# A change to a kernel

A Trainium2 kernel in raw Bass. Each change is traced through the code before it is run; then its result is given, and at the end why.

## The inputs

From the reference program:

~~~python
D_MODEL = 1024
BATCH = 1
SEQ = 256
DEPTH = 1
HG_HEADS = 4
HG_DK = 128
HG_DV = 128
HG_KEY_WIDTH = HG_HEADS * HG_DK
HG_WIDTH = HG_HEADS * HG_DV
HG_CHUNK = 64
MB_HEADS = 8
MB_DH = 64
MB_WIDTH = MB_HEADS * MB_DH
MB_BLOCK = 256
MB_TOPK = 3
MB_QCHUNK = 16
REL_BUCKETS = 32
REL_MAX_DIST = 128
N_GROUPS = 4
EXPERTS_PER_GROUP = 8
N_EXPERTS = N_GROUPS * EXPERTS_PER_GROUP
TOP_K = 2
EXPERT_HIDDEN = 512
MOE_BLOCK = 128
DN_ALPHA = (2.0 * DEPTH) ** 0.25
DN_BETA = (8.0 * DEPTH) ** -0.25
NORM_EPS = 1e-5
IN_SIZES = (HG_KEY_WIDTH, HG_KEY_WIDTH, HG_WIDTH, HG_WIDTH, MB_WIDTH, MB_WIDTH, MB_WIDTH, D_MODEL, D_MODEL)
IN_COLS = sum(IN_SIZES)
DEPTH_2 = 2
FOX_HEADS = 8
FOX_HEAD_DIM = 64
DIFF_HEADS = 4
DIFF_HEAD_DIM = 64
DIFF_V_DIM = 2 * DIFF_HEAD_DIM
FOX_WIDTH = FOX_HEADS * FOX_HEAD_DIM
DIFF_WIDTH = DIFF_HEADS * DIFF_V_DIM
MIX_WIDTH = FOX_WIDTH + DIFF_WIDTH
D_FF = 2816
Q_BLOCK = 128
ROPE_THETA = 10000.0
FFN_RES_WEIGHT = 0.5
IN_COLS_2 = int(sum(IN_SPLITS))
def setup_inputs(seed=0):
    out = dict(first_inputs(seed))
    for name, value in second_inputs(seed + 1).items():
        if name != "x":
            out[name + "_2"] = value
    return out
def setup_inputs(seed=0):
    import zlib
    import numpy as np
    out = dict(_drawn_inputs(seed))
    spreads = {}
    factors = {'lb_logits': 3.875,
     'hg_norm_g': 2.798,
     'rel_bias': 3.114,
     'b_group': 4.058,
     'b_expert': 4.35,
     'ffn1_norm_2': 4.287,
     'lambda_q1_2': 4.528,
     'diff_subln_2': 17.005,
     'ffn2_norm_2': 5.815,
     'final_norm_2': 7.493,
     'mix_norm_2': 2.973,
     'lambda_q2_2': 3.714,
     'lambda_k2_2': 3.305}
    for name, (base, spread) in spreads.items():
        noise = np.random.default_rng([zlib.crc32(name.encode()), seed]).standard_normal(out[name].shape)
        drawn = base * np.exp(spread * noise) if base else spread * noise
        out[name] = __import__('jax').numpy.asarray(drawn.astype(out[name].dtype))
    for name, factor in factors.items():
        out[name] = (out[name] * factor).astype(out[name].dtype)
    return out
~~~

## The kernel

This version passes the check below. Parts that the changes do not touch are left out, as marked.

~~~python
import math
from contextlib import ExitStack
import numpy as np
import concourse.bass as bass
from concourse import mybir
F32 = mybir.dt.float32
F32R = mybir.dt.float32r
I32 = mybir.dt.int32
ALU = mybir.AluOpType
ACT = mybir.ActivationFunctionType
AX = mybir.AxisListType
P = 128
T = 256
TT = T // P
D = 1024
KB = D // P
# ... lines 17 to 19 left out
MB_HEADS = 8
DH = 64
BUCKETS = 32
# ... lines 23 to 25 left out
EXPERTS = GROUPS * PER_GROUP
ROUTED = GROUPS + EXPERTS
TOP_K = 2
# ... lines 29 to 34 left out
PER_SLOT = 24
SLOT = PER_SLOT * P
RING = 8
PLACES = (6, 7, 0, 1, 5)
HI_BUFS = 3
PART_A = 16
FIRST_RAW = 4
VCOLS = 256
V_SLOTS = 4
T_BLOCKS = 36
# ... lines 45 to 50 stand in the diff
WITH_FORGET = MIX_ORDER.index("v2")
FORGET_BANKS = (6, 7)
HEADS_AT = ("d0", "d1", "d2", "d3", "f0", "f1", "f2", "f3")
VALUES_AT = ("v2", "v3", "v0", "v1")
PARTNERS_AFTER = {1: (0, 1), 3: (2,), 4: (3,)}
# ... lines 56 to 62 left out
LAYER_AT = FIRST_SLOTS + MOE_SLOTS
WINDOWS = T // WIN
GROUP = P // WIN
ASSIGNED = T * TOP_K
# ... lines 67 to 69 left out
LOCAL = T
SEEN = (slice(0, P), slice(P, 3 * P))
CONSTS = {"ident": P, "ones": P, "tri": P, "tri_strict": P, "band": SUB * SUB,
          "blk": P // SUB, "one_row": 2 * WIN - 1, "rev_group": GROUPS, "rev_expert": EXPERTS, "bucket": T,
# ... lines 74 to 80 left out
    at, out = 0, {}
# ... lines 82 to 96 left out
    return u % 4 if u < 8 else u % 2
def slot_of_block(i):
    n = i // 3
    return n if n < V_FIRST else n + V_SLOTS
def quarter_at(n):
# ... lines 102 to 114 stand in the diff
FIRST_SPLIT = FIRST_SLOTS + 2 * (THIRDS - 1)
FIRST_H = KB + PAIRS + 2 + KB
class Chain:
    def __init__(self, eng, sem):
        self.eng, self.sem, self.n = eng, sem, 0
# ... lines 120 to 133 left out
def program(nc, x_in, first_w, moe_w, layer_w, consts_in, late_in, iota_in, params_in, rows_in, b_v_in, out):
    ctx = ExitStack()
    with ctx:
        def sb(name, shape, dt=F32):
            return ctx.enter_context(nc.sbuf_tensor(name, shape, dt))
        def overlaid(name, shape, before, parts, after):
            with nc.sbuf_tensor(name, shape, F32) as first:
                pass
            if before:
                sb(f"{name}_before", [P, before])
# ... lines 144 to 146 left out
            return first, *later
        sems = {}
        def S(name):
            if name not in sems:
                sems[name] = ctx.enter_context(nc.semaphore(name))
            return sems[name]
# ... lines 153 to 160 left out
        ring, lo_first, w_hi, lo_last = overlaid("ring", [P, RING, SLOT], 0, {
# ... lines 162 to 170 left out
        meta = sb("meta", [1, 2 * EXPERTS], I32)
# ... lines 172 to 184 left out
        area, hi_front, skip_front, lo_front, hi_back, lo_back, _, h_split, hid_own = overlaid(
# ... lines 186 to 214 left out
        AREA_SLOTS = EXPERT_SLOTS * SLOT
        iota, picked = area[:, AREA_SLOTS:AREA_SLOTS + WINDOWS * P], area[:, AREA_SLOTS + WINDOWS * P:AREA_SLOTS + 10 * P]\
# ... lines 217 to 220 left out
        two = {n: after_sums[:, 4 * T + i * P:4 * T + (i + 1) * P] for i, n in enumerate(("sg", "hid", "hid_t"))}
        pick = after_sums[:, 6 * T:6 * T + TT * WIN].rearrange("p (j n) -> p j n", j=TT)
# ... lines 223 to 233 left out
        forget_masks = (h_t[:, 0:6, :].rearrange("p n t -> p (n t)").rearrange("p (h k) -> p h k", k=3 * P),
                        area[:, AREA - 6 * T:AREA].rearrange("p (h k) -> p h k", k=3 * P))
        gate_pair = three["ffn"].rearrange("p (n s) t -> p n s t", n=2)
        pair_t = (probs_t[:, :, :, :].rearrange("p u j t -> p u (j t)"),
                  three["ffn"].rearrange("p (u j) t -> p u (j t)", u=2))
        scratch = nc.dram_tensor("bias_rows_dram", [8, 2 * T], F32, kind="Internal").ap()
        forget_rows = nc.dram_tensor("forget_rows_dram", [8, T], F32, kind="Internal").ap()
# ... lines 241 to 247 stand in the diff
        def wide_hi(k):
            return lo_last[:, 0, (8 + k) * T:(9 + k) * T] if k < 4 else h_hi[:, k - 4, :]
        def wide_lo(k):
            return lo_last[:, 0, k * T:(k + 1) * T]
# ... lines 252 to 255 left out
        def first_raw(n):
            return ring[:, PLACES[n % FIRST_RAW], :]
        def first_lo(n):
            place = PLACES[n % FIRST_RAW]
# ... lines 260 to 264 left out
        def first_slot_used(eng, n):
            if n < AB_AT:
                eng.wait_ge(S("slot_used"), n + 1)
            elif n < AB_AT + 2:
                eng.wait_ge(S("ab_done"), 3 * (n - AB_AT + 1))
            elif n % 2 == AB_AT % 2:
# ... lines 271 to 278 left out
        def first_width(n):
            return V_SLOTS * KB // 2 * P if V_FIRST <= n < V_FIRST + V_SLOTS else KB * P if n == FIRST_SLOTS - 1 else SLOT
# ... lines 281 to 354 left out
        def slot_width(q):
            n = q % LAYER_SLOTS
            if is_ffn(q):
                n = n if n < MIX_AT else n - FFN2_AT
                return SLOT if n < GU_SLOTS - 1 else PART_A * P if n == GU_SLOTS - 1 else CHUNKS * P
# ... lines 360 to 362 left out
        def lo_of(q):
            place = PLACES[q % len(PLACES)]
# ... lines 365 to 367 left out
        def a_part(q):
            n = q % LAYER_SLOTS
            odd = has_b(q) and (n if n < MIX_AT else n - FFN2_AT) % 2
            return slice(0, KB * P if odd else PART_A * P if has_b(q) else slot_width(q))
        def b_part(q):
            return slice(a_part(q).stop, SLOT)
        EXPERT_SLOT_USED = ("expert_slot0_used", "expert_slot1_used", "expert_slot2_used", "down_done")
# ... lines 375 to 386 stand in the diff
        seen = probs[:, :, :, :].rearrange("p u j t -> p u (j t)")[:, :, 0:3 * P]
        seen_t = probs_t[:, :, :, :].rearrange("p u j t -> p u (j t)")[:, :, 0:3 * P]
# ... lines 389 to 396 stand in the diff
            for n in range(FIRST_SLOTS):
                if n == 0:
                    for i, landed in enumerate(third_landed):
                        cols = slice(THIRD * i, THIRD * (i + 1))
                        sp.dma_start(first_raw(0)[:, cols], first_w[0][:, cols]).then_inc(landed, 16)
                    sp.dma_start(params[:], params_in).then_inc(S("params_loaded"), 16)
                    continue
                if n == 2:
                    sp.dma_start(rows[:], rows_in).then_inc(S("tables_loaded"), 16)
                    sp.dma_start(consts[:], consts_in).then_inc(S("tables_loaded"), 16)
                if n >= FIRST_RAW:
                    first_slot_used(sp, n - FIRST_RAW)
                sp.dma_start(first_raw(n), first_w[n]).then_inc(layer_full[n % FIRST_RAW], 16)
                if n == V_FIRST:
                    everywhere = bass.AP(tensor=b_v_in.tensor, offset=0, ap=[[0, P], [1, V_SLOTS * VCOLS]])
                    sp.dma_start(b_v, everywhere).then_inc(S("tables_loaded"), 16)
# ... lines 413 to 439 stand in the diff
            settled(sp)
            for q in range(LAYERS * LAYER_SLOTS):
                at = q % len(PLACES)
                if q == len(PLACES) - 1:
                    sp.wait_ge(S("moe_done"), 1)
                elif q >= len(PLACES):
                    slot_consumed(sp, q - len(PLACES))
                cols = slice(0, slot_width(q))
                sp.dma_start(ring[:, PLACES[at], cols], layer_w[q][:, cols]).then_inc(layer_full[at], 16)
                layer, n = divmod(q - len(PLACES), LAYER_SLOTS)
                for i in PARTNERS_AFTER.get(n - MIX_AT, ()):
                    pair = slice(2 * i, 2 * i + 2)
                    sp.wait_ge(S("qk_read"), PAIRED * layer + i + 1)
                    for b in range(P // 32):
                        to, of = slice(32 * b, 32 * b + 32), slice(32 * (b ^ 1), 32 * (b ^ 1) + 32)
                        sp.dma_start(partner[to, pair, :], qk[of, pair, :]).then_inc(partner_landed[i % 2], 16)
                if layer >= 0 and n - MIX_AT == SPREAD_AFTER:
                    sp.wait_ge(S("ncum_ready"), layer + 1)
                    sp.dma_start(forget_rows, ncum[0:8, :]).then_inc(S("ncum_stored"), 16)
                    sp.wait_ge(S("ncum_stored"), 16 * (layer + 1))
                    sp.wait_ge(S("rope_done"), 4 * (layer + 1))
                    for i in range(2):
                        src = bass.AP(tensor=forget_rows.tensor, offset=4 * i * T, ap=[[0, P], [T, 4], [1, T]])
                        sp.dma_start(forget_masks[i][:, :, P:3 * P], src).then_inc(S(f"forget_landed{i}"), 16)
            for p in range(PAIRS):
                pair = slice(2 * p, 2 * p + 2)
                sp.wait_ge(S("h_made"), p + 1)
                sp.dma_start(out[:, pair, :], h_t[:, pair, :]).then_inc(S("stored"), 16)
            sp.wait_ge(S("stored"), 16 * PAIRS)
        @block.gpsimd
        def _(pool):
# ... lines 471 to 477 left out
            pool.dma_start(copies, bass.AP(tensor=scratch.tensor, offset=0, ap=[[0, P], [1, rows_of]]))\
                .then_inc(S("bias_moved"), 16)
            pool.wait_ge(S("bias_moved"), 2 * 16)
            src = bass.AP(tensor=copies.tensor, offset=P - 1, ap=[[rows_of - 1, P], [2 * T, MB_HEADS], [1, LOCAL]])
            pool.dma_start(bias, src).then_inc(S("bias_moved"), 16)
# ... lines 483 to 490 left out
            def normalised(layer, n):
                pool.wait_ge(S("pair_recip_ready"), 8 * layer + n + 1)
                first = 2 * (n % 2)
# ... lines 494 to 509 left out
            def scaled(layer, f):
                for c in range(CHUNKS):
                    n = CHUNKS * (2 * layer + f) + c
                    pool.wait_ge(S("gate_scaled"), n + 1)
                    up = gate_pair[:, n % 2, 1, :]
                    pool.tensor_tensor(up, up, stat[:, 3, :], ALU.mult).then_inc(S("up_scaled"), 1)
# ... lines 516 to 528 left out
            for p in range(PAIRS):
                pair = slice(2 * p, 2 * p + 2)
# ... lines 531 to 548 left out
        def _(pe):
            def half(bank, i, parts=P):
# ... lines 551 to 557 left out
            def second_norm_sums():
                for p in range(PAIRS):
                    pe.wait_ge(S("x_updates"), PAIRS + p + 1)
                    for k in (2 * p, 2 * p + 1):
                        last = pe.matmul(half(0, 0), ones, x_t[:, k, :], start=k == 0, stop=k == KB - 1)
                last.then_inc(S("sum_ready"), 1)
# ... lines 564 to 569 left out
                for i in range(2):
                    pe.wait_ge(S("folded"), 3 + i)
                    for k in (4 + 2 * i, 5 + 2 * i):
                        for j in range(TT):
                            last = pe.matmul(ps[1][:, j:j + 1], h_t[:, k, j * P:(j + 1) * P], ones[:, 0:1],
                                             start=i == j == 0 and k == 4, stop=k == KB - 1, skip_group_check=True)
                last.then_inc(S("sum_ready"), 1)
# ... lines 577 to 591 left out
            def score(n):
# ... lines 593 to 596 left out
                for j in range(TT):
                    for unit in range(2):
                        rows_of = slice(DH * unit, DH * (unit + 1))
                        last = pe.matmul(ps[2 + unit][:, SEEN[j]], mq[rows_of, n, j * P:(j + 1) * P],
                                         mk[rows_of, n, 0:(j + 1) * P], start=True, stop=True)
                last.then_inc(S("score_done"), 1)
            def turn(n):
# ... lines 604 to 606 left out
                for unit in range(2):
                    for i in range(3):
                        last = pe.transpose(ps[6 + unit][:, i * P:(i + 1) * P],
                                            seen[:, 2 * (n % 2) + unit, i * P:(i + 1) * P], ident)
                last.then_inc(S("turned"), 1)
            def values(n):
# ... lines 613 to 618 left out
                for i in range(TT):
                    for unit in range(2):
                        at = 512 + (2 * n + unit) * DH
                        last = pe.matmul(ps[5][DH * unit:DH * (unit + 1), i * P:T], vtok[:, i, at:at + DH],
                                         seen_t[:, unit, i * T:(i + 1) * T - i * P], start=i == 0, stop=i == TT - 1,
                                         skip_group_check=True)
                last.then_inc(S("o_ready"), 1)
            pe.wait_ge(S("x_loaded"), 16)
            def diagonal(d):
                pe.wait_ge(S("band_p_ready"), d + 1)
                for h in range(HG_HEADS):
                    last = pe.matmul(ps[4][WIN * h:WIN * (h + 1), 0:T], const("one_row")[:, WIN - 1 - d:2 * WIN - 1 - d],
                                     band_p[:, d % 2, h, :], start=d == 0, stop=d == SUB - 1)
                last.then_inc(S("band_done"), 1)
            def turn_band():
                pe.wait_ge(S("band_rows_ready"), 1)
                for j in range(TT):
                    last = pe.transpose(ps[4][:, j * P:(j + 1) * P], band_rows[:, j * P:(j + 1) * P], ident)
                last.then_inc(S("band_turned"), 1)
            def level(m):
# ... lines 639 to 644 left out
                for h in range(HG_HEADS):
                    if m == 3:
                        last = pe.matmul(ps[7][:, h * P:(h + 1) * P], k_hg[:, h, 0:P], q_hg[:, h, P:T],
                                         start=True, stop=True)
                    for j in range(TT if m < 3 else 0):
                        late_t = q_hg[:, h, j * P:(j + 1) * P].rearrange("p (c two l) -> p c two l", two=2, l=n)[:, :, 1, :]
                        at = (2 * h + j) * (P // 2)
                        last = pe.matmul(ps[(2, 3, 6)[m]][:, at:at + P // 2].rearrange("p (c l) -> p c l", l=n),
                                         k_hg[:, h, j * P:(j + 1) * P], late_t, start=True, stop=True)
                last.then_inc(S("level_done"), 1)
            def hg_out():
# ... lines 656 to 658 left out
                for h in range(HG_HEADS):
# ... lines 660 to 662 left out
                    last = pe.matmul(ps[bank][:, h % 2 * T + P:(h % 2 + 1) * T], vtok[:, 1, h * P:(h + 1) * P],
                                     hg_scores[:, h, 2, :], start=False, stop=True, skip_group_check=True)
                last.then_inc(S("hg_o_ready"), 1)
            def hg_sums():
                pe.wait_ge(S("hg_sq_ready"), 1)
                for n in range(HG_HEADS * TT):
                    last = pe.matmul(ps[3][:, n:n + 1], sq[:, n // 2, n % 2 * P:(n % 2 + 1) * P], ones[:, 0:1],
                                     start=True, stop=True)
                last.then_inc(S("hg_sum_ready"), 1)
            def hg_factors():
                pe.wait_ge(S("factor_ready"), 1)
                for n in range(HG_HEADS * TT):
                    last = pe.matmul(ps[6 + n // 4][:, n % 4 * P:(n % 4 + 1) * P],
                                     diff_stat[:, n:n + 1].to_broadcast([P, P]), ident, start=True, stop=True)
                last.then_inc(S("factor_spread"), 1)
# ... lines 678 to 810 left out
            for j in range(2, KB):
# ... lines 812 to 815 left out
                for k in range(KB):
                    last = out_block(j, k)
                if j % 2:
                    last.then_inc(S("wide_done"), 1)
                elif j == 6:
                    last.then_inc(S("slot_used"), 1)
# ... lines 822 to 829 left out
            pe.matmul(half(0, 0), ones, x_t[:, KB - 1, :], start=False, stop=True).then_inc(S("sum_ready"), 1)
# ... lines 831 to 855 left out
            for j in range(TT):
                for k in range(KB):
                    last = pe.transpose(ps[4 + 2 * j + k // 4][:, k % 4 * P:(k % 4 + 1) * P],
                                        h_t[:, k, j * P:(j + 1) * P], ident)
            last.then_inc(S("x_tok_done"), 1)
# ... lines 861 to 878 left out
            def combine(start, told=None):
                for side in range(2):
                    for g in range(GROUP):
                        rows_of = slice(WIN * g, WIN * (g + 1))
                        m = pe.matmul(half(4 + g, side), y[rows_of, side, :], share_t[rows_of, :],
# ... lines 884 to 893 stand in the diff
            pe.wait_ge(S("combine_zero"), 1)
# ... lines 895 to 905 stand in the diff
                    settled(pe)
                    for j in range(TT):
                        for g in range(GROUP):
                            m = pe.matmul(ps[2][WIN * g:WIN * (g + 1), 0:T], pick[:, j, :],
                                          x_tok[:, j, T * g:T * (g + 1)], start=j == 0, stop=j == TT - 1)
                    m.then_inc(S("picked_done"), 1)
                    pe.wait_ge(S("picked_ready"), before + w + 1)
                    settled(pe)
                    for side in range(2):
                        m = pe.transpose(ps[1][:, P * (1 + side):P * (2 + side)], picked[:, side, :], ident)
                    m.then_inc(S("picked_turned"), 1)
# ... lines 917 to 923 stand in the diff
                                          start=k == 0, stop=k == KB - 1)
                        if k == 2:
                            m.then_inc(S("expert_slot0_used"), 1)
                        elif k == 5:
                            m.then_inc(S("expert_slot1_used"), 1)
                    m.then_inc(S("up_done"), 1)
                    pe.wait_ge(S("y_ready"), before + w + 1)
# ... lines 931 to 934 left out
                    m.then_inc(S("share_turned"), 1)
                    pe.wait_ge(S("hid_ready"), before + w + 1)
                    settled(pe)
                    pe.transpose(ps[1][:, 0:P], two["hid"], ident).then_inc(S("hid_turned"), 1)
# ... lines 939 to 945 stand in the diff
                                          start=k == 0, stop=k == 3)
                        if k == 0:
                            m.then_inc(S("expert_slot2_used"), 1)
                    m.then_inc(S("down_done"), 1)
            with pe.Fori(0, ROUNDS) as turn:
# ... lines 951 to 957 stand in the diff
            def norm_sum(value):
                pe.wait_ge(S("sq_summed"), value - 1)
                pe.matmul(half(norm_bank(value), 0), ones, sq[:, 0, :], start=True, stop=True).then_inc(S("sum_ready"), 1)
            def weight_product(out_ap, q, at, b_hi, b_lo, start, stop, **flags):
                return product(out_ap, hi_of(q)[:, at:at + P], lo_of(q)[:, at:at + P], b_hi, b_lo,
# ... lines 963 to 975 left out
            def swiglu(layer, f):
# ... lines 977 to 980 left out
                def gate_up(c):
# ... lines 982 to 984 left out
                    elif value > 1 and first_bank == norm_bank(value):
                        pe.wait_ge(S("var_ready"), 3 + value)
                    elif value == 1 and first_bank == 4:
# ... lines 988 to 1010 left out
                def down(j):
# ... lines 1012 to 1030 left out
            def mixer(layer):
# ... lines 1032 to 1038 left out
                def project(u):
# ... lines 1040 to 1046 left out
                    for part, k in sorted(order, key=lambda n: n[1]) if u == 0 else order:
# ... lines 1048 to 1051 left out
                        first = part == k == 0 if u == 0 else k == 0
# ... lines 1053 to 1095 left out
                def turn(n):
# ... lines 1097 to 1201 left out
        def _(act):
# ... lines 1203 to 1206 left out
            def squares(waited, value):
                for p in range(PAIRS):
                    act.wait_ge(S(waited), PAIRS * (value - 1) + p + 1)
                    settled(act)
                    pair = slice(2 * p, 2 * p + 2)
                    act.activation(sq[:, pair, :], x_t[:, pair, :], ACT.Square).then_inc(S("sq_ready"), 1)
# ... lines 1213 to 1227 left out
            def split_hi(n):
                act.wait_ge(layer_full[n % FIRST_RAW], 16 * (n // FIRST_RAW + 1))
                if n >= HI_BUFS:
                    first_slot_used(act, n - HI_BUFS)
                if n < 2:
                    for i in range(THIRDS):
                        if n == 0:
                            act.wait_ge(third_landed[i], 16)
# ... lines 1236 to 1250 left out
            def copy_levels():
                act.wait_ge(S("level_done"), 4)
                act.wait_ge(S("intra_ready"), 1)
                for m in range(3):
                    n = SUB << m
                    src = ps[(2, 3, 6)[m]][:, :].rearrange("p (h j c l) -> p h j c l", h=4, j=TT, l=n)
# ... lines 1257 to 1267 left out
            def evacuate(u):
# ... lines 1269 to 1274 left out
                for side in range(2):
                    b = BLOCK_ORDER[i + side]
                    src, by = ps[bank][:, side * T:(side + 1) * T], param("b_in", b)
# ... lines 1278 to 1298 left out
            def hg_hi(i):
                act.wait_ge(S("hg_normed"), i + 1)
                pair = slice(2 * i, 2 * i + 2)
                act.copy(hi_front[:, pair, :], h_t[:, pair, :]).then_inc(S("h_hi_ready"), 1)
# ... lines 1303 to 1392 left out
            with act.Fori(0, EXPERTS) as e:
                packed = act.value_load(meta[0:1, bass.ds(e, 1)], min_val=1,
                                        max_val=16 * (EXPERTS + ASSIGNED // WIN) + WINDOWS)
                before, passes = packed // 16, packed % 16
                with act.Fori(0, passes) as w:
                    act.wait_ge(S("picked_done"), before + w + 1)
                    settled(act)
                    act.copy(picked, ps[2][:, 0:T].rearrange("p (s n) -> p s n", s=2)).then_inc(S("picked_ready"), 1)
                    act.wait_ge(S("up_done"), before + w + 1)
                    settled(act)
                    act.activation(two["sg"], ps[0][:, 0:P], ACT.Silu).then_inc(S("moe_silu"), 1)
                    act.wait_ge(S("share_turned"), before + w + 1)
                    settled(act)
                    act.copy(share_t, ps[2][:, T:2 * T]).then_inc(S("share_t_ready"), 1)
                    act.wait_ge(S("down_done"), before + w + 1)
                    settled(act)
                    act.copy(y, ps[3][:, 0:T].rearrange("p (s n) -> p s n", s=2)).then_inc(S("y_ready"), 1)
            act.copy(lbs[:, 0:1], lbs[:, 4:5]).then_inc(S("moe_done"), 1)
            def hi_a(q):
                if q >= LAYERS * LAYER_SLOTS:
                    return
                act.wait_ge(layer_full[q % len(PLACES)], 16 * (LAYER_FULL[q % len(PLACES)] + q // len(PLACES) + 1))
                if q >= HI_BUFS:
                    slot_consumed(act, q - HI_BUFS)
                cols = a_part(q)
                act.copy(hi_of(q)[:, cols], ring[:, PLACES[q % len(PLACES)], cols]).then_inc(S("hi_a_ready"), 1)
            def hi_b(q):
                if has_b(q) and q < LAYERS * LAYER_SLOTS:
                    cols = b_part(q)
                    act.copy(hi_of(q)[:, cols], ring[:, PLACES[q % len(PLACES)], cols]).then_inc(S("hi_b_ready"), 1)
# ... lines 1423 to 1428 left out
            def square(p):
                pair = slice(2 * p, 2 * p + 2)
                act.activation(sq[:, pair, :], x_t[:, pair, :], ACT.Square).then_inc(S("sq_ready"), 1)
# ... lines 1432 to 1512 left out
            def mixer(layer):
                at = LAYER_SLOTS * layer + MIX_AT
                value = 3 * layer + 2
                def evacuate(u):
# ... lines 1517 to 1519 left out
                    for j in range(TT):
                        src = ps[FORGET_BANKS[j]][:, 0:VCOLS] if u == WITH_FORGET else \
# ... lines 1522 to 1544 left out
                def diff_root(i):
                    pair = h_t[:, 2 * i:2 * i + 2, :]
# ... lines 1547 to 1625 left out
        def _(dve):
# ... lines 1627 to 1631 left out
            def scores_in(n):
# ... lines 1633 to 1636 left out
                first = 2 * (n % 2)
# ... lines 1638 to 1647 left out
            def reciprocals(n):
                dve.wait_ge(S("exp_ready"), n + 1)
                first = 2 * (n % 2)
# ... lines 1651 to 1701 left out
            def rms_factor(value):
                dve.wait_ge(S("sum_ready"), 4 + value)
                ts(stat[:, 1, :], half_of(norm_bank(value)), 1.0 / D, EPS, ALU.mult, ALU.add).then_inc(S("var_ready"), 1)
# ... lines 1705 to 1739 left out
            def factor_of_tokens(bank, sums, n):
                dve.wait_ge(S("sum_ready"), sums)
                ts(r_tok[:], ps[bank][:, 0:TT], 1.0 / D, EPS, ALU.mult, ALU.add).then_inc(S("var_ready"), 1)
# ... lines 1743 to 1747 left out
            def second_norm():
# ... lines 1749 to 1751 left out
                for p in range(PAIRS):
                    pair = x_t[:, 2 * p:2 * p + 2, :]
                    stt(pair, over(ps[0][:, 0:T], 2), -1.0 / D, pair, ALU.mult, ALU.add).then_inc(S("centred"), 1)
# ... lines 1755 to 1760 left out
                ts(r_tok[:], ps[1][:, 0:TT], 1.0 / D, EPS, ALU.mult, ALU.add).then_inc(S("var_ready"), 1)
# ... lines 1762 to 1783 left out
            def residual_scaled(p):
                pair = x_t[:, 2 * p:2 * p + 2, :]
                tt(pair, pair, over(stat[:, 2, :], 2), ALU.mult).then_inc(S("scaled"), 1)
# ... lines 1787 to 1891 left out
            def hg_norm(i):
# ... lines 1893 to 1896 left out
                tt(h_t[:, pair, :], grow[:, pair, :], halves(6 + i), ALU.mult).then_inc(S("hg_normed"), 1)
# ... lines 1898 to 2001 left out
            for p in range(PAIRS):
                pair = x_t[:, 2 * p:2 * p + 2, :]
                stt(pair, over(ps[0][:, 0:T], 2), -1.0 / D, pair, ALU.mult, ALU.add).then_inc(S("centred"), 1)
# ... lines 2005 to 2014 left out
            ts(r_tok[:], ps[1][:, 0:TT], 1.0 / D, EPS, ALU.mult, ALU.add).then_inc(S("var_ready"), 1)
# ... lines 2016 to 2081 left out
            dve.tensor_copy(meta[0:1, 0:EXPERTS], packed_f).then_inc(S("meta_ready"), 1)
            dve.wait_ge(S("iota_loaded"), 16)
            dve.wait_ge(S("meta_ready"), 1)
            with dve.Fori(0, EXPERTS) as e:
                packed = dve.value_load(meta[0:1, bass.ds(e, 1)], min_val=1,
                                        max_val=16 * (EXPERTS + ASSIGNED // WIN) + WINDOWS)
                before, passes_r = packed // 16, packed % 16
                with dve.Fori(0, passes_r) as w:
                    first = nc.s_assert_within(w * P, 0, (WINDOWS - 1) * P,
# ... lines 2091 to 2100 left out
                    dve.wait_ge(S("picked_turned"), before + w + 1)
# ... lines 2102 to 2106 left out
                    dve.wait_ge(S("moe_silu"), before + w + 1)
                    settled(dve)
                    tt(two["hid"], two["sg"], ps[0][:, P:2 * P], ALU.mult).then_inc(S("hid_ready"), 1)
                    dve.wait_ge(S("hid_turned"), before + w + 1)
# ... lines 2111 to 2121 left out
            def swiglu(layer, f):
# ... lines 2123 to 2131 left out
                for c in range(CHUNKS):
# ... lines 2133 to 2135 left out
                    both, sg, hid = gate_pair[:, n % 2], gate_pair[:, n % 2, 0, :], gate_pair[:, n % 2, 1, :]
                    tt(both, bank[:, first_bank:first_bank + 2, 0:T], both, ALU.add).then_inc(S("halves_summed"), 1)
# ... lines 2138 to 2174 left out
            def mixer(layer):
# ... lines 2176 to 2182 left out
                def rope(i):
                    dve.wait_ge(partner_landed[i % 2], 4 * 16 * (2 * layer + i // 2 + 1))
                    pair, other = qk[:, 2 * i:2 * i + 2, :], partner[:, 2 * i:2 * i + 2, :]
                    own.mark(tt(other, other, over(late("sin"), 2), ALU.mult))
                    own(tt(pair, pair, over(late("cos"), 2), ALU.mult))
                    tt(pair, pair, other, ALU.add).then_inc(S("rope_done"), 1)
                def forget_mask(n):
                    i, first = (n - 4) // 2, n % 2 * 2
# ... lines 2191 to 2196 left out
                def scores_in(n):
# ... lines 2198 to 2202 left out
                    first = 2 * (n % 2)
# ... lines 2204 to 2215 left out
                def reciprocals(n):
                    dve.wait_ge(S("pair_exp_ready"), PAIRED * layer + n + 1)
                    first = 2 * (n % 2)
# ... lines 2219 to 2232 left out
                def diff_reciprocal(i):
                    dve.wait_ge(S("od_std_ready"), 2 * layer + i + 1)
                    pair = h_t[:, 2 * i:2 * i + 2, :]
                    own(dve.reciprocal(pair, pair))
                def diff_norm(i):
                    pair = slice(2 * i, 2 * i + 2)
# ... lines 2239 to 2342 left out
            for p in range(PAIRS):
                pair = h_t[:, 2 * p:2 * p + 2, :]
                tt(pair, pair, over(ps[0][:, T:2 * T], 2), ALU.mult).then_inc(S("h_made"), 1)
def constant_tables():
# ... lines 2347 to 2349 left out
    half = BUCKETS // 2
# ... lines 2351 to 2358 left out
    tables = {
# ... lines 2360 to 2366 left out
        "full": np.tile(WIN * np.arange(1, WINDOWS) + 0.5, (P, 1)),
        "lam_init": np.tile(np.array([[v, 1.0 - v] for v in init]).reshape(1, -1), (P, 1)),
    }
    inv = (1.0 / (np.float32(10000.0) ** (np.arange(0, DH, 2, dtype=np.float32) / np.float32(DH)))).astype(np.float32)
    angle = np.concatenate([t.astype(np.float32)[:, None] * inv[None, :]] * 2, axis=1)
# ... lines 2372 to 2375 left out
    iota = np.tile((1 + WIN * np.arange(WINDOWS)[:, None, None] + np.arange(WIN)[None, None, :]
                    + np.zeros((1, GROUP, 1))).reshape(1, WINDOWS * P), (P, 1))
    pack = lambda names, of: np.concatenate([np.asarray(of[n], np.float32) for n in names], axis=1)
    return pack(CONSTS, tables), pack(("cos", "sin", "causal"), late), iota.astype(np.float32)
def sub_blocks(w):
    k, n = w.shape
    return w.reshape(k // P, P, n // P, P).transpose(1, 2, 0, 3)
def flat(*parts):
    return np.concatenate([p.reshape(P, -1) for p in parts], axis=1)
def slots(a, n):
    full = np.zeros((P, n * SLOT), np.float32)
    full[:, :a.shape[1]] = a
    return full.reshape(P, n, SLOT).transpose(1, 0, 2)
def token_major(w):
    out = []
    for v in range(w.shape[1] // VCOLS):
        part = w[:, v * VCOLS:(v + 1) * VCOLS].reshape(KB, P, VCOLS).transpose(1, 0, 2)
        out.append(slots(flat(part), 1))
    return np.concatenate(out)
def columns(v):
    return v.reshape(-1, P).T
FORGET = slice(3 * MB_HEADS * DH, 3 * MB_HEADS * DH + 8)
def layouts(i):
    w, b = i["w_in"][0], i["b_in"][0]
    at = {}
    first = 0
    for name, n in (("q", 512), ("f", 512), ("v", 512), ("g", 512), ("mq", 512), ("mk", 512), ("mv", 512),
                    ("ga", 1024), ("gb", 1024)):
        at[name] = slice(first, first + n)
        first += n
    early, later = ("q", "f", "g"), ("mq", "mk", "ga", "gb")
    blocks = slots(flat(*[sub_blocks(w[:, at[n]]) for n in ("q", "f", "mq", "mk", "g", "ga", "gb")]), T_BLOCKS // 3)
    value_slots = token_major(np.concatenate([w[:, at["v"]], w[:, at["mv"]]], axis=1))
    ab = np.concatenate([sub_blocks(i["w_proj_a"][0]), sub_blocks(i["w_proj_b"][0])], axis=2)
    router = np.concatenate([i["w_group"][0], i["w_expert"][0]], axis=1).reshape(KB, P, ROUTED).transpose(1, 0, 2)
# ... lines 2411 to 2421 stand in the diff
        for first, name in ((0, "ffn1"), (FFN2_AT, "ffn2")):
            gu, down = i[f"{name}_w_gate_up_2"][n], i[f"{name}_w_down_2"][n]
            gate_up = np.stack([sub_blocks(gu[:, :D_FF]), sub_blocks(gu[:, D_FF:])], axis=2)
            layer_w[at_n + first:at_n + first + GU_SLOTS] = slots(flat(gate_up), GU_SLOTS)
            by_block = down.reshape(CHUNKS, P, KB, P).transpose(1, 2, 0, 3)
            for j in range(KB):
                layer_w[at_n + first + GU_SLOTS + j] = slots(flat(by_block[:, j]), 1)[0]
# ... lines 2429 to 2432 left out
        w_out = i["w_out_2"][n].reshape(KB, P, D)
        m = at_n + MIX_AT
        for u, (what, j) in enumerate(MIX_ORDER):
            j = int(j)
            if u == WITH_FORGET:
                both = np.concatenate([dv[:, (j - 2) * VCOLS:(j - 1) * VCOLS], w2[:, FORGET]], axis=1)
                layer_w[m + u] = slots(flat(both.reshape(KB, P, VCOLS + 8).transpose(1, 0, 2)), 1)[0]
                continue
            layer_w[m + u] = v[j] if what == "v" else slots(flat(heads[what][0][:, j], heads[what][1][:, j]), 1)[0]
        for j, ks in enumerate(((4, 5), (6, 7), (0, 1), (2, 3))):
            layer_w[m + LAYER_UNITS + j] = slots(flat(*[w_out[k] for k in ks]), 1)[0]
    b_in = np.concatenate([columns(b[at[n]]) for n in early + later], axis=1)
    rel = np.zeros((P, MB_HEADS), np.float32)
    rel[:BUCKETS] = i["rel_bias"]
    per_layer = []
    for n in range(LAYERS):
        lam = np.zeros((P, 4), np.float32)
        for c, name in enumerate(("lambda_q1_2", "lambda_k1_2", "lambda_q2_2", "lambda_k2_2")):
# ... lines 2451 to 2459 left out
    x = i["x"][0].T.reshape(KB, P, T).transpose(1, 0, 2)
    consts, late, iota = constant_tables()
    late = np.concatenate([late] + [np.tile(i["forget_bias_2"].reshape(1, -1), (P, 1))], axis=1)
    return {"x": x, "first_w": first_w, "moe_w": moe_w, "layer_w": layer_w, "consts": consts, "late": late,
# ... lines 2464 to 2476 left out
~~~

## The check

Each version is built for the chip and then run in the instruction-level simulator with its race detector on. The run must end, and the outputs must be finite and agree with the reference within bounds. A version can fail by a data race, a semaphore race, a deadlock, NaN or inf, wrong values, a read of memory that it has not written, or a refusal by the build. The simulator fills memory that was never written with NaN and refuses most reads of bytes that still belong to an earlier tile. The race detector takes semaphore waits and drains, with what follows from them, as order. Queue order serves between TensorE's matmuls and transposes, except in the row-tile case below; on another engine it does not order a compute instruction's write after an earlier compute instruction's read, whatever the distance. It also counts as data races, when nothing orders them, two engines on one PSUM bank and 32-partition quadrant, reads included; two matmuls from different row tiles of one tiling mode into one bank and quadrant; and two Pool instructions in which different Q7 cores both read or both write the same 16 partitions, the cores being counted from each operand's start partition. A wait on an engine's compute instruction covers its earlier compute instructions. Most reads of SBUF or PSUM bytes last written under another tensor's name are refused, padding included.

## Change 1, to the kernel above

~~~diff
--- before.py
+++ after.py
@@ -45,6 +45,7 @@
 FIRST_SLOTS = 16 + 6
 EXPERT_SLOTS = 4
 MOE_SLOTS = EXPERTS * EXPERT_SLOTS
+EXPERT_PAIRS = EXPERT_SLOTS // 2
 WIN = 32
 PAIRED = 8
 MIX_ORDER = ("d0", "d1", "v2", "d2", "d3", "f0", "f1", "v3", "f2", "f3", "v0", "v1")
@@ -102,13 +103,12 @@
     return 4 + n // 4, n % 4
 BAND_AT = [quarter_at(n) for n in (4, 5, 9, 10, 13, 15, 16, 18, 19, 24, 25, 28, 31, 32, 35, 36)]
 AB_AT, OUT_AT = 16, 64
-MOE_RING = (0, 1, 6, 7, 5, 3, 4, 2)
+MOE_RING = (0, 1, 6, 7, 2, 3, 4, 5)
 EXPERT_SETS = 3
-AREA_FULL = (0, 2, 1, 3)
 ROUNDS = EXPERTS // EXPERT_SETS
 LAST_EXPERTS = EXPERTS % EXPERT_SETS
 FIRST_FULL = [len(range(i, FIRST_SLOTS, FIRST_RAW)) if i < FIRST_RAW else 1 for i in range(len(PLACES))]
-LAYER_FULL = [n + (ROUNDS if i < EXPERT_SLOTS else 0) for i, n in enumerate(FIRST_FULL)]
+LAYER_FULL = [n + (i < EXPERT_SLOTS) for i, n in enumerate(FIRST_FULL)]
 THIRDS = 3
 FIRST_UNREAD = 8
 THIRD = SLOT // THIRDS
@@ -241,7 +241,6 @@
         copies = nc.dram_tensor("bias_copies_dram", [P, MB_HEADS * 2 * T], F32, kind="Internal").ap()
         bank = ctx.enter_context(nc.psum_tensor("bank", [P, 8, 512], F32))
         ps = [bank[:, i, :] for i in range(8)]
-        ring_full = [S(f"ring_full{i}") for i in range(RING)]
         partner_landed = [S("even_partner_landed"), S("odd_partner_landed")]
         def gate_rows(b):
             return one["gates"][:, b, :] if b < 8 else one["gates_mid"][:, b - 8, :] if b < 12 else f_hg[:, b - 12, :]
@@ -375,12 +374,16 @@
         def settled(eng):
             eng.sem_inc(S("waits_passed"), 1)
         layer_full = [S(f"layer_full{i}") for i in range(len(PLACES))]
-        moe_full = ring_full + [layer_full[i] for i in AREA_FULL]
-        third_landed = layer_full[0], layer_full[4], ring_full[RING - 1]
+        pair_full = [S(f"pair_full{i}") for i in range(EXPERT_SETS * EXPERT_PAIRS)]
+        last_full = layer_full[0:EXPERT_SLOTS]
+        third_landed = layer_full[0], layer_full[4], S("last_third_landed")
         def moe_slot(m):
             return ring[:, MOE_RING[m], :] if m < RING else area[:, (m - RING) * SLOT:(m - RING + 1) * SLOT]
-        def moe_fills(m):
-            return 16 * FIRST_FULL[AREA_FULL[m - RING]] if m >= RING else 16 * (m == RING - 1)
+        def moe_pair(i):
+            if 2 * i < RING:
+                first = MOE_RING[2 * i]
+                return ring[:, first:first + 2, :].rearrange("p a n -> p (a n)")
+            return area[:, (2 * i - RING) * SLOT:(2 * i + 2 - RING) * SLOT]
         diff_stat = ffs[:, 3, 0, :]
         first_bias = negb_tile[:, 4:12]
         ones, ident = const("ones"), const("ident")
@@ -389,8 +392,9 @@
         block = ctx.enter_context(nc.Block())
         @block.sync
         def _(sp):
-            def fill(m, src):
-                sp.dma_start(moe_slot(m), src).then_inc(moe_full[m], 16)
+            def fill(m):
+                half = slice(m % 2 * SLOT, (m % 2 + 1) * SLOT)
+                sp.dma_start(moe_slot(m), moe_w[m // 2][:, half]).then_inc(pair_full[m // 2], 16)
             def slot_of(w, at):
                 return w[bass.ds(at, 1)].rearrange("a p n -> (a p) n")
             sp.dma_start(x_t[:], x_in).then_inc(S("x_loaded"), 16)
@@ -413,27 +417,40 @@
             sp.wait_ge(S("mixed_ready"), KB)
             sp.wait_ge(S("hi_a_ready"), first_split(FIRST_SLOTS - 2))
             for m in (RING, RING + 1, RING + 3):
-                fill(m, moe_w[m])
+                fill(m)
             for m, n in ((0, 18), (1, 19), (5, 19), (2, 20), (6, 20), (4, 21), (7, 21)):
                 first_slot_used(sp, n)
-                fill(m, moe_w[m])
-            fill(RING + 2, moe_w[RING + 2])
+                fill(m)
+            fill(RING + 2)
             sp.wait_ge(S("logits_done"), 2)
-            fill(3, moe_w[3])
+            fill(3)
             sp.wait_ge(S("meta_ready"), 1)
+            def passes_until(done):
+                return sp.value_load(meta[0:1, bass.ds(EXPERTS + done + 1, 1)], min_val=1,
+                                     max_val=EXPERTS + ASSIGNED // WIN)
             def refill(done, held, source):
-                before = sp.value_load(meta[0:1, bass.ds(EXPERTS + done + 1, 1)], min_val=1,
-                                       max_val=EXPERTS + ASSIGNED // WIN)
+                before = passes_until(done)
+                for i in range(EXPERT_PAIRS):
+                    sp.wait_ge(S(EXPERT_SLOT_USED[2 * i + 1]), before)
+                    pair = EXPERT_PAIRS * held + i
+                    sp.dma_start(moe_pair(pair), source(i)).then_inc(pair_full[pair], 16)
+            def refill_last(done, held):
+                before = passes_until(done)
                 for i in range(EXPERT_SLOTS):
                     sp.wait_ge(S(EXPERT_SLOT_USED[i]), before)
-                    fill(EXPERT_SLOTS * held + i, source(i))
+                    m = EXPERT_SLOTS * (EXPERTS - 1) + i
+                    half = slice(m % 2 * SLOT, (m % 2 + 1) * SLOT)
+                    sp.dma_start(moe_slot(EXPERT_SLOTS * held + i), moe_w[m // 2][:, half]).then_inc(last_full[i], 16)
             with sp.Fori(0, ROUNDS - 1) as turn:
                 for held in range(EXPERT_SETS):
                     done = EXPERT_SETS * turn + held
-                    refill(done, held, lambda i: slot_of(moe_w, EXPERT_SLOTS * (done + EXPERT_SETS) + i))
+                    refill(done, held, lambda i: slot_of(moe_w, EXPERT_PAIRS * (done + EXPERT_SETS) + i))
             for held in range(LAST_EXPERTS):
                 done = EXPERTS - LAST_EXPERTS - EXPERT_SETS + held
-                refill(done, held, lambda i: moe_w[EXPERT_SLOTS * (done + EXPERT_SETS) + i])
+                if held < LAST_EXPERTS - 1:
+                    refill(done, held, lambda i: moe_w[EXPERT_PAIRS * (done + EXPERT_SETS) + i])
+                else:
+                    refill_last(done, held)
             before = sp.value_load(meta[0:1, 2 * EXPERTS - 1:2 * EXPERTS], min_val=1,
                                    max_val=EXPERTS + ASSIGNED // WIN)
             sp.wait_ge(S("down_done"), before)
@@ -884,10 +901,13 @@
                                       start=start and side == 0, stop=True, skip_group_check=True)
                         if told and side:
                             m.then_inc(S(told), 1)
-            def expert_weights(n0, at, turn):
-                m = n0 + at // SLOT
-                if at % SLOT < D:
-                    pe.wait_ge(moe_full[m], moe_fills(m) + 16 + 16 * turn)
+            def expert_weights(held, at, turn, last):
+                m = EXPERT_SLOTS * held + at // SLOT
+                if last:
+                    if at % SLOT < D:
+                        pe.wait_ge(last_full[at // SLOT], 16 * (FIRST_FULL[at // SLOT] + 1))
+                elif at % (2 * SLOT) < D:
+                    pe.wait_ge(pair_full[m // 2], 32 + 16 * turn)
                     settled(pe)
                 return moe_slot(m)[:, at % SLOT:at % SLOT + D]
             pe.wait_ge(S("x_tok_ready"), 1)
@@ -895,11 +915,10 @@
             combine(True)
             keep_clock(3, 0)
             pe.wait_ge(S("meta_ready"), 1)
-            def expert(turn, held):
+            def expert(turn, held, last=False):
                 packed = pe.value_load(meta[0:1, bass.ds(EXPERT_SETS * turn + held, 1)], min_val=1,
                                        max_val=16 * (EXPERTS + ASSIGNED // WIN) + WINDOWS)
                 before, passes = packed // 16, packed % 16
-                n0 = EXPERT_SLOTS * held
                 with pe.Fori(0, passes) as w:
                     pe.wait_ge(S("share_t_ready"), before + w + 1)
                     pe.wait_ge(S("select_ready"), before + w + 1)
@@ -917,7 +936,7 @@
                     pe.wait_ge(S("picked_t_ready"), before + w + 1)
                     settled(pe)
                     for k in range(KB):
-                        weights = expert_weights(n0, k * D, turn)
+                        weights = expert_weights(held, k * D, turn, last)
                         tokens = picked_t[:, k % 2, k // 2 * WIN:(k // 2 + 1) * WIN]
                         for g in range(GROUP):
                             m = pe.matmul(ps[0][WIN * g:WIN * (g + 1), 0:T], tokens, weights[:, T * g:T * (g + 1)],
@@ -939,7 +958,7 @@
                     pe.wait_ge(S("hid_t_ready"), before + w + 1)
                     settled(pe)
                     for k in range(4):
-                        weights = expert_weights(n0, (KB + k) * D, turn)
+                        weights = expert_weights(held, (KB + k) * D, turn, last)
                         tokens = two["hid_t"][:, k * WIN:(k + 1) * WIN]
                         for g in range(GROUP):
                             m = pe.matmul(ps[3][WIN * g:WIN * (g + 1), 0:T], tokens, weights[:, T * g:T * (g + 1)],
@@ -951,7 +970,7 @@
                 for held in range(EXPERT_SETS):
                     expert(turn, held)
             for held in range(LAST_EXPERTS):
-                expert(ROUNDS, held)
+                expert(ROUNDS, held, held == LAST_EXPERTS - 1)
             pe.wait_ge(S("moe_done"), 1)
             combine(False, "wide_done")
             second_norm_sums()
@@ -2411,11 +2430,12 @@
     first_w = np.concatenate([
         blocks[:V_FIRST], value_slots[list(V_ORDER)], blocks[V_FIRST:],
         slots(flat(ab, sub_blocks(i["w_out"][0]), router), 6)])
-    moe_w = np.empty((MOE_SLOTS, P, SLOT), np.float32)
+    moe_w = np.empty((MOE_SLOTS // 2, P, 2 * SLOT), np.float32)
     for e in range(EXPERTS):
         up = i["w_gate_up"][0, e].reshape(KB, P, 2, GROUP, P).transpose(1, 0, 3, 2, 4)
         down = i["w_down"][0, e].reshape(4, P, D).transpose(1, 0, 2)
-        moe_w[4 * e:4 * e + 4] = slots(flat(up, down), 4)
+        both = flat(up, down).reshape(P, EXPERT_PAIRS, 2 * SLOT)
+        moe_w[EXPERT_PAIRS * e:EXPERT_PAIRS * (e + 1)] = both.transpose(1, 0, 2)
     layer_w = np.empty((LAYERS * LAYER_SLOTS, P, SLOT), np.float32)
     for n in range(LAYERS):
         at_n = n * LAYER_SLOTS
~~~

### Trace

**Step 1. Hunks in order.**
- Constants: `EXPERT_PAIRS` = 2; `MOE_RING` tail (5,3,4,2) becomes (2,3,4,5); `AREA_FULL` goes; `LAYER_FULL` adds 1 instead of `ROUNDS` for the first four entries.
- `ring_full` (8 semaphores) goes.
- `pair_full` (6 semaphores) arrives; `last_full = layer_full[0:EXPERT_SLOTS]`; `last_third_landed` replaces `ring_full[7]`; `moe_pair` is added and `moe_fills` removed.
- SP: `fill` writes half-pairs; `refill` moves two-slot DMAs; `refill_last` handles the last expert slot by slot on `last_full`.
- PE: `expert_weights` takes `held` and `last`, with new waits; `expert` takes `last`.
- Host: `moe_w` becomes 64 x 128 x 6144.

**Step 2. Constants and the host layout.** `EXPERTS` = 4·8 = 32, so `ROUNDS` = 10 and `LAST_EXPERTS` = 2. `SLOT` = 24·128 = 3072. `FIRST_SLOTS` = 22, so `FIRST_FULL` = [6,6,5,5,1]. One expert is 12·1024 = 12288 columns, which is exactly two pairs of 6144. `flat(up, down).reshape(P, 2, 6144).transpose(1, 0, 2)` places pair i of expert e at index 2e+i. Slot m of the old layout is the half `m % 2` of pair `m // 2`, as `fill` has it. The layout agrees.

**Step 3. Are two-slot destinations contiguous?** `MOE_RING[2 * i]` gives 0, 6, 2, 4 for i = 0..3, and the odd entries are 1, 7, 3, 5, so each pair is adjacent. For i = 4 and 5 the area slice is slots 0..1 and 2..3. The views keep the names `ring` and `area`. Each partition row is 24 KiB, contiguous on both sides, and partitions come from dim 0, so the operands are legal.

**Step 4. Does the new place map collide with the first layer's slots?** Only m = 4 (place 5, now 2) and m = 7 (place 2, now 5) swap. Both are filled in the tail `(4, 21), (7, 21)`, after the same `first_slot_used(sp, 21)`. The swap therefore keeps each place behind the same wait.

**Step 5. The pair semaphores over the loop.** Every pair gets two initial fills, total 32: (0,1), (2,3), (4,5), (6,7), (8,9), (10,11). Fills 3 and 10 come late, but PE waits for the full 32 at turn 0, which only both can complete.
- Turn 1, held 0, expert 3: the refill at done = 0 adds 16, and PE waits 48.
- Turn 5 waits 112, after five refills.
- Turn 9, held 2, expert 29: nine refills, 32 + 144 = 176, as awaited.
- Turn 10, held 0, expert 30: nine refills plus the one from `held < LAST_EXPERTS - 1` give 192, as awaited.

Each refill follows PE's use of the previous contents, whose wait needed the previous total, so no two turns' increments mix.

**Step 6. Write-after-read on the pairs.** `EXPERT_SLOT_USED[2 * i + 1]` is `expert_slot1_used` (k = 5, the last product of slot 1) for pair 0 and `down_done` for pair 1. TensorE matmuls complete in program order, so slot 0 is covered by the later increment. `before` is the pass total through expert `done`. In `refill_last` the four separate semaphores match k = 2, 5, 8 and the end. These writes are ordered.

**Step 7. The first-layer third.** `third_landed[2]` now has its own semaphore with a single increment of 16, and the split waits for 16. The former `16 * (m == RING - 1)` offset is no longer needed. Nothing is left over.

**Step 8. The missing `settled(pe)` in the `last` branch.** `settled` only increments `waits_passed`. A wait without it stands before matmuls in `diagonal`: `pe.wait_ge(S("band_p_ready"), d + 1)` followed directly by `pe.matmul`. The wait itself orders the read, so no printed line makes the increment part of the ordering.

**Step 9. The last expert's semaphore.** `refill_last(28, 1)` runs at `held` = 1: done = 32 − 2 − 3 + 1 = 28. It loads expert 31 into moe slots 4..7, places 2..5, with `.then_inc(last_full[i], 16)`, where `last_full[i]` is `layer_full[i]`. PE reads with `pe.wait_ge(last_full[at // SLOT], 16 * (FIRST_FULL[at // SLOT] + 1))`, which is 112, 112, 96, 96 for slots 0..3. Before these fills the counts are 96, 96, 80, 80. The numbers are exact.

Question: can anything else raise `layer_full[0..3]` before PE passes those waits? The next SP lines read `meta[0:1, 2 * EXPERTS - 1:2 * EXPERTS]`, index 63 = `EXPERTS + 30 + 1`. By the `passes_until` indexing that is the pass total through expert 30, not 31. SP then does `sp.wait_ge(S("down_done"), before)`, `settled(sp)`, and enters the layer loop. For q = 0..3 the loop has no wait: `q == len(PLACES) - 1` first holds at q = 4, where `moe_done` is awaited. So q = 0 issues `sp.dma_start(ring[:, 6, cols], ...).then_inc(layer_full[0], 16)` once expert 30 is done, and q = 1, 2, 3 raise `layer_full[1..3]`.

**Step 10. Is the landing of `refill_last` ordered before those issues?** Its DMAs are issued after expert 28 frees its slots. The only SP wait between them and q = 0 is `down_done` through expert 30. Experts 29 and 30 read `pair_full[4]`, `pair_full[5]`, `pair_full[0]` and `pair_full[1]`; nothing there waits for `last_full`. PE's wait for expert 31 comes after that point. So the load of expert 31's slot 0 and the q = 0 load can both be in flight on `layer_full[0]`.

The Trainium skill's page "DMA: Bandwidth & Descriptors" states that completion is not FIFO per issuing engine, and that two in-flight DMAs sharing one semaphore can let a wait pass before the earlier data has fully landed. At 96, PE's wait for 112 can be met by q = 0's 16 or by a mixture. That is a wait which different increments can meet.

Before the change, expert 31 used `ring_full[4..7]`, and the `layer_full` fills ended with expert 29, whose weights PE had awaited before expert 30's `down_done`. That order is what the change drops.

**Step 11. The other reader of `layer_full`.** `hi_a(0)` waits 16·(7+0+1) = 128, the total of both loads, so ACT is sound. Data places do not collide: q = 0..3 write 6, 7, 0, 1, while expert 31 holds 2..5, and place 5 is written only after `moe_done`. The fault is confined to PE's four waits.

**Step 12. Weighing.** The layout, places, pair counts and slot reuse hold. One fault remains: `last_full` shares `layer_full[0..3]` with unordered layer loads, against PE's waits at 112 and 96. It follows from program structure, so a detector of unordered increments should report it even if the loads land in issue order in the run. A stale read of the weights would only follow from it on some schedules. The forecast is a semaphore race at the last expert's weights.

Verdict before the run: it fails with a semaphore race (chance of passing: 8 in 100).

### Result

The version failed with a semaphore race.

~~~text
SemaphoreRace: PE (I-3277) waits for semaphore $102 layer_full0 >= 112, which can be met by SP (I-253) (incremented it to 112) and also by SP (I-271) (incremented it to 128): on hardware the wait may pass after either.
~~~

## Trying a fix

Steps 9 and 10 found this fault: `layer_full0 >= 112` is PE's wait for slot 0 of expert 31, SP (I-253) is the `refill_last` load, and SP (I-271) is the q = 0 layer load. SP must see each `last_full[i]` land before it issues q = 0 to 3.

~~~diff
--- before.py
+++ after.py
@@ -455,4 +455,6 @@
                                    max_val=EXPERTS + ASSIGNED // WIN)
             sp.wait_ge(S("down_done"), before)
+            for i in range(EXPERT_SLOTS):
+                sp.wait_ge(last_full[i], 16 * (FIRST_FULL[i] + 1))
             settled(sp)
             for q in range(LAYERS * LAYER_SLOTS):
~~~

SP waits for 112, 112, 96 and 96, the totals after `refill_last`, so the increments of q = 0 to 3 come after those that PE counts. The first four places are cured alike, without a new semaphore. The loads depend only on expert 28's slots, so no cycle of waits arises. The remaining risk is a hidden second fault, such as the missing `settled(pe)` in the `last` branch or a pair refill. Chance of passing: 86 in 100.

The patched version passed the check.

The check found no race once SP had waited for 112, 112, 96 and 96; the patched version was not run on a chip. The patch cures the fault and keeps `last_full` and the pair loads. It orders somewhat more than the fault requires: q = 0 needs only `last_full[0]`, but now waits for all four loads, where one wait before each of q = 0 to 3 would do. The missing `settled(pe)` did no harm.

## Why change 1 failed

The deciding rule is in the Trainium skill's "DMA: Bandwidth & Descriptors": DMAs in flight on one semaphore can satisfy a wait before the earlier one has landed. An increment that the wait did not count is safe if it is ordered after the wait, or after the increments that the wait counted. Before the change expert 31 signalled on `ring_full[4]` to `ring_full[7]`, which no layer load raises. On a chip PE could read stale weights, but this version was not run on one.

The trace in hindsight. The forecast was right. Steps 9 and 10 decided it, and both hold. The result names the pair for `layer_full0`; the same race on `layer_full1` to `layer_full3` follows from the same lines, though only the first is reported.

Recounted: 96, 112 and 128 for `layer_full0` and `layer_full1`; 80, 96 and 112 for `layer_full2` and `layer_full3`; 192 for expert 30's pairs. Step 11's 16·(7+0+1) = 128 holds too.

Step 8's finding on `settled` is supported by the patched version, which leaves it out of the `last` branch and passed. Step 4 rested on `first_slot_used`, partly left out.

To carry over. When a change moves a DMA's completion onto a semaphore that a later phase also increments, and a wait counts the first load but not the next, check that the issuing queue waits for the first load, or for something that implies it has been awaited, before it issues the next load on that semaphore; exact counts alone do not show it.
